# A change to a kernel

A Trainium2 kernel in Tile for eight cores. Each change is traced through the code before it is run; then its result is given, and at the end why.

## The inputs

From the reference program:

~~~python
D_MODEL = 1024
BATCH = 1
SEQ = 2048
DEPTH = 1
D_MIX = D_MODEL
HEAD_DIM = 64
W_A = D_MIX // 4
W_B = D_MIX // 4
W_C = D_MIX - W_A - W_B
N_HEADS_A = W_A // HEAD_DIM
N_Q_HEADS = W_C // HEAD_DIM
GQA_GROUP = 4
N_KV_HEADS = N_Q_HEADS // GQA_GROUP
KV_W = N_KV_HEADS * HEAD_DIM
CHUNK = 128
CONV_WIDTH = 31
CONV_PAD = CONV_WIDTH // 2
WINDOW = 128
BLOCK = 128
N_BUCKETS = 32
MAX_DISTANCE = 128
LN_EPS = 1e-5
NEG_INF = -1e30
DEEPNORM_ALPHA = (2 * DEPTH) ** 0.25
DEEPNORM_BETA = (8 * DEPTH) ** -0.25
SPLITS = (W_A, W_A, W_A,
          W_B, W_B, W_B,
          W_C, KV_W, KV_W, W_C)
D_IN = 3 * W_A + 3 * W_B + 2 * W_C + 2 * KV_W
kernel_name = 'hybrid_gmlp_conformer_swa_deepnorm'
_drawn_inputs = setup_float32
def setup_float32(seed: int = 0) -> dict:
    key = jax.random.key(0)
    ks = jax.random.split(key, 20)
    f32 = jnp.float32
    nrm = lambda k, shape: jax.random.normal(k, shape, f32)
    return {
        'x': nrm(ks[0], (BATCH, SEQ, D_MODEL)),
        'ln_in_g': 1.0 + 0.05 * nrm(ks[1], (D_MODEL,)),
        'ln_in_b': 0.02 * nrm(ks[2], (D_MODEL,)),
        'w_in': nrm(ks[3], (DEPTH, D_MODEL, D_IN)) * D_MODEL ** -0.5,
        'gmlp_ln_g': 1.0 + 0.05 * nrm(ks[4], (DEPTH, W_A)),
        'gmlp_ln_b': 0.02 * nrm(ks[5], (DEPTH, W_A)),
        'w_spatial': nrm(ks[6], (DEPTH, N_HEADS_A, CHUNK, CHUNK)) * CHUNK ** -0.5,
        'b_spatial': 1.0 + 0.1 * nrm(ks[7], (DEPTH, N_HEADS_A, CHUNK)),
        'conv_w': nrm(ks[8], (DEPTH, CONV_WIDTH, W_B)) * CONV_WIDTH ** -0.5,
        'conv_b': 0.02 * nrm(ks[9], (DEPTH, W_B)),
        'conv_ln_g': 1.0 + 0.05 * nrm(ks[10], (DEPTH, W_B)),
        'conv_ln_b': 0.02 * nrm(ks[11], (DEPTH, W_B)),
        'attn_sink': 0.5 * nrm(ks[12], (DEPTH, N_Q_HEADS)),
        'rel_bias': 0.5 * nrm(ks[13], (N_BUCKETS, N_Q_HEADS)),
        'w_out': nrm(ks[14], (DEPTH, D_MIX, D_MODEL)) * (D_MIX ** -0.5) * DEEPNORM_BETA,
        'post_ln_g': 1.0 + 0.05 * nrm(ks[15], (DEPTH, D_MODEL)),
        'post_ln_b': 0.02 * nrm(ks[16], (DEPTH, D_MODEL)),
    }
def setup_float32(seed=0):
    import zlib
    import numpy as np
    out = dict(_drawn_inputs(seed))
    spreads = {}
    factors = {'gmlp_ln_g': 8.0,
     'gmlp_ln_b': 45.328,
     'b_spatial': 5.95,
     'conv_b': 8.0,
     'conv_ln_g': 8.0,
     'conv_ln_b': 43.067,
     'attn_sink': 64.0,
     'rel_bias': 5.396,
     'post_ln_b': 2.861}
    for name, (base, spread) in spreads.items():
        noise = np.random.default_rng([zlib.crc32(name.encode()), seed]).standard_normal(out[name].shape)
        drawn = base * np.exp(spread * noise) if base else spread * noise
        out[name] = __import__('jax').numpy.asarray(drawn.astype(out[name].dtype))
    for name, factor in factors.items():
        out[name] = (out[name] * factor).astype(out[name].dtype)
    return out
def setup_inputs():
    return {k: jnp.asarray(v).astype(jnp.bfloat16) for k, v in setup_float32(0).items()}
~~~

## The kernel

This version passes the check below. Lines that stand in the diff are not repeated here, as marked.

~~~python
import math
import ml_dtypes
import numpy as np
import concourse.bass as bass
from concourse import mybir
from concourse.libnrt import PhysicalAddress, get_dma_mask_from_physical, logical_to_physical_core_id
F32 = mybir.dt.float32
# ... lines 8 to 19 stand in the diff
        b = n
    else:
        v = np.float32(np.log(np.float32(n) / np.float32(8.0))) / np.float32(math.log(128 / 8)) * np.float32(8)
        b = min(8 + int(v), 15)
    return b + (16 if rel > 0 else 0)
def kernel(tc, ins, outs):
    nc = tc.nc
    out = outs[0]
    x = ins["x"][0]
    w_in = ins["w_in"][0]
# ... lines 30 to 36 stand in the diff
    c_bf = nc.inline_tensor(c_np.astype(bf), name="cmat")
    oh = np.zeros((32, 512), np.float32)
    ml = np.zeros((8, 512), np.float32)
    for j in range(511):
        rel = j - 255
        if abs(rel) <= 128:
            oh[_bucket(rel), j] = 1.0
        else:
# ... lines 45 to 118 stand in the diff
        nc.sync.dma_start(out=wo[64:128, 4:8, :], in_=w_out[768:1024].rearrange("(k p) n -> p k n", p=64))
# ... lines 120 to 392 stand in the diff
~~~

## The check

Each version is built for the chip and then run in the instruction-level simulator with its race detector on. The run must end, and the outputs must be finite and agree with the reference within bounds. A version can fail by a data race, a semaphore race, a deadlock, NaN or inf, wrong values, a read of memory that it has not written, or a refusal by the build. The simulator fills memory that was never written with NaN and refuses most reads of bytes that still belong to an earlier tile. Tile gives a tile its slot at its first write; tiles of one tag take their slots in the order in which the code first writes them, while other ready work may be reordered; a deadlock over slots is found when the kernel is built.

## Change 1, to the kernel above

~~~diff
--- before.py
+++ after.py
@@ -8,12 +8,13 @@
 BF = mybir.dt.bfloat16
 ACT = mybir.ActivationFunctionType
 OP = mybir.AluOpType
-AX = mybir.AxisListType
 NEG = -1e30
 EPS = 1e-5
 ALPHA = 2.0 ** 0.25
+SP = mybir.EngineType.SP
+POOL = mybir.EngineType.Pool
 def input_shard_spec():
-    return {}
+    return {"x": (None, ("core_a", "core_b", "hbm"), None)}
 def _bucket(rel):
     n = abs(rel)
     if n < 8:
@@ -30,7 +31,7 @@
     w_out = ins["w_out"][0]
     bf = ml_dtypes.bfloat16
     ident_np = np.eye(128, dtype=np.float32)
-    c_np = np.zeros((128, 384), np.float32)
+    c_np = np.zeros((128, 288), np.float32)
     c_np[:, 0:128] = ident_np
     c_np[:, 128:256] = ident_np[:, ::-1]
     c_np[:, 256:288] = np.tile(np.eye(32, dtype=np.float32), (4, 1))
@@ -45,74 +46,168 @@
             ml[:, j] = NEG
     ml[:, 511] = NEG
     oh_d = nc.inline_tensor(oh.astype(bf), name="onehot")
-    ml_d = nc.inline_tensor(ml.astype(np.float32), name="maskline")
-    fl = np.zeros((8, 128, 4), np.float32)
-    fl[0, :, 0] = NEG
-    fl[7, :, 1] = NEG
-    fl[:, :, 2:4] = 1.0
-    fl[0, :, 2] = 0.0
-    fl[7, :, 3] = 0.0
-    fl_d = nc.inline_tensor(fl, name="flags")
+    ml_d = nc.inline_tensor(ml.astype(bf), name="maskline")
     with (
         tc.sbuf_pool(name="sb", bufs=1) as sb,
         tc.sbuf_pool(name="wk", bufs=2) as wk,
         tc.psum_pool(name="ps", bufs=1) as ps,
-        tc.dram_pool(name="dr", bufs=1) if False else tc.tile_pool(name="dr", bufs=1, space=bass.MemoryType.DRAM) as dr,
+        tc.tile_pool(name="dr", bufs=1, space=bass.MemoryType.DRAM) as dr,
+        tc.manual_schedule(engines={SP}),
     ):
         def ptile(tag, bufs, shape, dt=F32):
             return ps.tile(shape, dt, name=tag, tag=tag, bufs=bufs)
         def pA(shape, dt=F32):
-            return ptile("pA", 4, shape, dt)
-        pid = nc.sync.partition_id()
-        xs = sb.tile([128, 4, 1024], BF, name="xs")
-        xv = x.rearrange("(n p) d -> n p d", p=128)
-        tl = [(pid * 2 + 15) % 16, pid * 2, pid * 2 + 1, (pid * 2 + 2) % 16]
-        for i in (1, 2, 0, 3):
-            nc.sync.dma_start(out=xs[:, i, :], in_=xv[bass.ds(tl[i], 1)].rearrange("o p d -> p (o d)"))
-        cm = sb.tile([128, 384], BF, name="cm")
-        nc.scalar.dma_start(out=cm[:], in_=c_bf[:, :])
-        ident = cm[:, 0:128]
-        jrev = cm[:, 128:256]
-        eye32 = cm[:, 256:288]
+            return ptile("pA", 3, shape, dt)
+        mm = nc.tensor.matmul
+        xs = sb.tile([128, 2, 1024], BF, name="xs")
+        for i in range(2):
+            nc.sync.dma_start(out=xs[:, i, :], in_=x[i * 128:(i + 1) * 128, :])
+        cm = sb.tile([128, 288], BF, name="cm")
+        oht = sb.tile([32, 512], BF, name="oht")
+        mlt = sb.tile([8, 512], BF, name="mlt")
+        rb = sb.tile([32, 8], BF, name="rb")
         vrow = sb.tile([32, 128], BF, name="vrow")
         nc.vector.memset(vrow[:], 0.0)
+        nc.scalar.dma_start(out=oht[:], in_=oh_d[:, :])
+        nc.scalar.dma_start(out=rb[:], in_=ins["rel_bias"][:, :])
+        nc.scalar.dma_start(out=mlt[:], in_=ml_d[:, :])
+        nc.scalar.dma_start(out=cm[:], in_=c_bf[:, :])
         nc.scalar.dma_start(out=vrow[0:8, :], in_=ins["ln_in_g"].rearrange("(k p) -> k p", p=128))
         nc.scalar.dma_start(out=vrow[8:16, :], in_=ins["ln_in_b"].rearrange("(k p) -> k p", p=128))
         nc.scalar.dma_start(out=vrow[16:18, :], in_=ins["conv_b"][0].rearrange("(k p) -> k p", p=128))
         nc.scalar.dma_start(out=vrow[18:20, :], in_=ins["conv_ln_g"][0].rearrange("(k p) -> k p", p=128))
         nc.scalar.dma_start(out=vrow[20:22, :], in_=ins["conv_ln_b"][0].rearrange("(k p) -> k p", p=128))
-        nc.scalar.dma_start(out=vrow[22:26, :], in_=ins["b_spatial"][0])
+        ident = cm[:, 0:128]
+        jrev = cm[:, 128:256]
+        eye32 = cm[:, 256:288]
         wt = sb.tile([128, 8, 2816], BF, name="wt")
         wv = w_in.rearrange("(k p) n -> p k n", p=128)
         def wload(a, b):
             nc.sync.dma_start(out=wt[:, :, a:b], in_=wv[:, :, a:b])
+        wload(2048, 2304)
+        zt0 = sb.tile([128, 1], F32, name="zt0")
+        nc.vector.memset(zt0[:], 0.0)
+        gl0 = sb.tile([128, 1], BF, name="gl0")
+        nc.scalar.activation(gl0[:], zt0[:], ACT.Gelu_apprx_tanh)
+        mhalf = sb.tile([128, 2], F32, name="mhalf")
+        nc.gpsimd.memset(mhalf[:], -0.5)
+        ones = sb.tile([128, 128], BF, name="ones")
+        nc.gpsimd.memset(ones[:], 1.0 / 256.0)
+        one1 = sb.tile([128, 128], BF, name="one1")
+        nc.gpsimd.memset(one1[:], 1.0)
+        wl = sb.tile([8, 8, 4, 32], BF, name="wl")
+        nc.gpsimd.memset(wl[:].rearrange("u g s c -> u (g s c)").bitcast(F32), 0.0)
+        kvy = sb.tile([128, 4, 288], BF, name="kvy")
+        for b in (0, 3):
+            nc.gpsimd.memset(kvy[:, b, :], 0.0)
+            nc.gpsimd.memset(kvy[:, b, 287:288], NEG)
+        nc.gpsimd.memset(kvy[:, 1:3, 286:288], 0.0)
+        pl = pA([8, 512])
+        mm(pl[:], lhsT=rb[:], rhs=oht[:], start=True, stop=True)
+        lin = sb.tile([8, 512], BF, name="lin")
+        nc.vector.tensor_tensor(lin[:], pl[:], mlt[:], op=OP.add)
+        lind = dr.tile([8, 512], BF, name="lind")
+        nc.sync.dma_start(out=lind[:], in_=lin[:])
+        wload(768, 1280)
         wload(0, 512)
-        oht = sb.tile([32, 512], BF, name="oht")
-        nc.scalar.dma_start(out=oht[:], in_=oh_d[:, :])
-        mlt = sb.tile([8, 512], F32, name="mlt")
-        nc.scalar.dma_start(out=mlt[:], in_=ml_d[:, :])
-        rb = sb.tile([32, 8], BF, name="rb")
-        nc.scalar.dma_start(out=rb[:], in_=ins["rel_bias"][:, :])
-        flg = sb.tile([128, 4], F32, name="flg")
-        nc.sync.dma_start(out=flg[:], in_=fl_d[bass.ds(pid, 1)].rearrange("o p f -> p (o f)"))
-        wload(1536, 2304)
+        bt = sb.tile([128, 8, 640], BF, name="bt")
+        la = lind[:]
+        nc.sync.dma_start(out=bt[:, :, 128:512], in_=bass.AP(la.tensor, la.offset, [[1, 128], [512, 8], [1, 384]]))
         sink = sb.tile([128, 8], BF, name="sink")
-        nc.scalar.dma_start(out=sink[:], in_=ins["attn_sink"][0].partition_broadcast(128))
+        nc.sync.dma_start(out=sink[:], in_=ins["attn_sink"][0].partition_broadcast(128))
+        wload(1536, 2048)
+        bsr = sb.tile([1, 4, 128], BF, name="bsr")
+        nc.sync.dma_start(out=bsr[:], in_=ins["b_spatial"][:, :, :])
         wsr = sb.tile([128, 4, 128], BF, name="wsr")
-        nc.scalar.dma_start(out=wsr[:], in_=ins["w_spatial"][0].rearrange("h i j -> i h j"))
+        nc.sync.dma_start(out=wsr[:], in_=ins["w_spatial"][0].rearrange("h i j -> i h j"))
         gAb = sb.tile([128, 2, 256], BF, name="gAb")
-        nc.scalar.dma_start(out=gAb[:, 0, :], in_=ins["gmlp_ln_g"][0].partition_broadcast(128))
-        nc.scalar.dma_start(out=gAb[:, 1, :], in_=ins["gmlp_ln_b"][0].partition_broadcast(128))
-        wl = sb.tile([8, 8, 4, 32], BF, name="wl")
-        nc.vector.memset(wl[:], 0.0)
+        nc.sync.dma_start(out=gAb[:, 0, :], in_=ins["gmlp_ln_g"][0].partition_broadcast(128))
+        nc.sync.dma_start(out=gAb[:, 1, :], in_=ins["gmlp_ln_b"][0].partition_broadcast(128))
         cw = ins["conv_w"][0]
         for s in range(4):
             nu = 8 if s < 3 else 7
-            nc.scalar.dma_start(out=wl[0:nu, :, s, :], in_=cw[s::4].rearrange("u (g c) -> u g c", c=32))
-        wload(768, 1280)
+            nc.sync.dma_start(out=wl[0:nu, :, s, :], in_=cw[s::4].rearrange("u (g c) -> u g c", c=32))
         wload(2304, 2816)
+        xh = sb.tile([128, 2, 1024], BF, name="xh")
+        xT = sb.tile([128, 8, 256], BF, name="xT")
+        def rstd_of(var_ap, n, tag, eps=EPS):
+            v = wk.tile([128, n], F32, name=tag + "v")
+            nc.vector.tensor_scalar(v[:], var_ap, eps, None, op0=OP.add)
+            r = wk.tile([128, n], F32, name=tag + "r")
+            nc.gpsimd.tensor_tensor(r[:], v[:], mhalf[:, 0:n], op=OP.pow)
+            return r
+        pv = pA([128, 32], BF)
+        nc.tensor.transpose(pv[:], vrow[:], ident[0:32, 0:32])
+        fv = sb.tile([128, 32], F32, name="fv")
+        nc.vector.tensor_copy(fv[:], pv[:])
+        for i in range(2):
+            st = wk.tile([128, 2, 6], F32, name="st")
+            for h in range(2):
+                nc.vector.bn_stats(st[:, h, :], xs[:, i, h * 512:(h + 1) * 512])
+            mv = wk.tile([128, 2], F32, name="mv")
+            nc.vector.bn_aggr(mv[:], st[:])
+            r = rstd_of(mv[:, 1:2], 1, "ln")
+            nc.vector.tensor_scalar(xh[:, i, :], xs[:, i, :], mv[:, 0:1], r[:, 0:1], op0=OP.subtract, op1=OP.mult)
+            pt = pA([128, 8, 128], BF)
+            for k in range(8):
+                nc.tensor.transpose(pt[:, k, :], xh[:, i, k * 128:(k + 1) * 128], ident)
+            for k in range(8):
+                o = xT[:, k, i * 128:(i + 1) * 128]
+                if k in (1, 4, 6):
+                    nc.scalar.activation(o, pt[:, k, :], ACT.Identity, bias=fv[:, 8 + k:9 + k], scale=fv[:, k:k + 1])
+                else:
+                    nc.vector.tensor_scalar(o, pt[:, k, :], fv[:, k:k + 1], fv[:, 8 + k:9 + k], op0=OP.mult, op1=OP.add)
+        pvv = pA([128, 2, 128])
+        for i in range(2):
+            for k in range(8):
+                mm(pvv[:, i, :], lhsT=xT[:, k, i * 128:(i + 1) * 128], rhs=wt[:, k, 2176:2304], start=(k == 0), stop=(k == 7))
+        nc.scalar.copy(kvy[:, 1:3, 128:256], pvv[:])
+        pk = pA([128, 2, 128])
+        for k in range(8):
+            mm(pk[:].rearrange("p a b -> p (a b)"), lhsT=wt[:, k, 2048:2176], rhs=xT[:, k, :], start=(k == 0), stop=(k == 7))
+        nc.vector.tensor_copy(kvy[:, 1:3, 0:128], pk[:])
+        def fproj(w0):
+            p = pA([128, 2, 256])
+            for ct in range(2):
+                for k in range(8):
+                    mm(p[:, ct, :], lhsT=wt[:, k, w0 + ct * 128:w0 + ct * 128 + 128], rhs=xT[:, k, :], start=(k == 0), stop=(k == 7))
+            return p
+        y = sb.tile([128, 2, 288], BF, name="y")
+        nc.vector.memset(y[:, :, 286:288], 0.0)
+        pb = fproj(1024)
+        pa = fproj(768)
+        thb = wk.tile([128, 2, 256], BF, name="tha")
+        nc.scalar.activation(thb[:], pb[:], ACT.Tanh, scale=0.5)
+        nc.vector.scalar_tensor_tensor(y[:, :, 15:271], thb[:], 1.0, pa[:], op0=OP.add, op1=OP.mult)
+        nc.gpsimd.tensor_copy(kvy[:, 1, 256:286].rearrange("p (a b) -> p a b", a=2), y[:, :, 15:30])
+        nc.gpsimd.tensor_copy(kvy[:, 2, 256:286].rearrange("p (a b) -> p a b", a=2), y[:, :, 256:271])
+        halo = [kvy[:, 0, :], kvy[:, 3, :]]
+        with tc.collective(replica_groups=[list(range(8))], shared_outs=halo, sems=1, alternate_barrier_sems=True) as cc:
+            for arm in tc.SwitchCoreId([POOL]):
+                rk = arm.logical % 8
+                base = arm.logical - rk
+                ph = [logical_to_physical_core_id(base + q, arm.node_id_4, trn_type="TRN2") for q in range(8)]
+                inc = 0
+                for nb, dst, src in ((rk - 1, 0, 1), (rk + 1, 3, 2)):
+                    if 0 <= nb < 8:
+                        pa_ = PhysicalAddress.from_phys(ph[nb], node_id=arm.node_id_4)
+                        cc.remote_dma(kvy[:, dst, :], kvy[:, src, :], remote_sem=cc.sems[0], pid=pa_.pnc, routing_id=pa_.rid,
+                                      dma_engine_mask=get_dma_mask_from_physical(arm.pa.phys, ph[nb]))
+                        inc += bin(get_dma_mask_from_physical(ph[nb], ph[rk])).count("1")
+                cc.wait_inc(cc.sems[0], inc, acquire=halo)
+        nc.gpsimd.tensor_copy(y[:, :, 0:15], kvy[:, 3, 256:286].rearrange("p (a b) -> p a b", a=2))
+        nc.gpsimd.tensor_copy(y[:, :, 271:286], kvy[:, 0, 256:286].rearrange("p (a b) -> p a b", a=2))
+        flg = sb.tile([128, 2], F32, name="flg")
+        nc.gpsimd.tensor_copy(flg[:, 0:1], kvy[:, 0, 287:288])
+        nc.gpsimd.tensor_copy(flg[:, 1:2], kvy[:, 3, 287:288])
+        yd = dr.tile([256, 288], BF, name="yd")
+        nc.sync.dma_start(out=yd[:].rearrange("(t p) n -> p t n", p=128), in_=y[:])
         wload(512, 768)
         wload(1280, 1536)
+        y4 = sb.tile([128, 8, 284], BF, name="y4")
+        ya_ = yd[:]
+        for s in range(4):
+            nc.sync.dma_start(out=y4[32 * s:32 * s + 32], in_=bass.AP(ya_.tensor, ya_.offset + s, [[288, 32], [288 * 32, 8], [1, 284]]))
         wo = sb.tile([128, 8, 1024], BF, name="wo")
         nc.sync.dma_start(out=wo[:, 0:4, :], in_=w_out[0:512].rearrange("(k p) n -> p k n", p=128))
         nc.sync.dma_start(out=wo[0:64, 4:8, :], in_=w_out[512:768].rearrange("(k p) n -> p k n", p=64))
@@ -120,273 +215,217 @@
         gpb = sb.tile([128, 2, 1024], BF, name="gpb")
         nc.sync.dma_start(out=gpb[:, 0, :], in_=ins["post_ln_g"][0].partition_broadcast(128))
         nc.sync.dma_start(out=gpb[:, 1, :], in_=ins["post_ln_b"][0].partition_broadcast(128))
-        mhalf = sb.tile([128, 256], F32, name="mhalf")
-        nc.gpsimd.memset(mhalf[:], -0.5)
-        ones = sb.tile([128, 128], BF, name="ones")
-        nc.gpsimd.memset(ones[:], 1.0 / 256.0)
-        ots = []
-        for c in range(2):
-            t = sb.tile([128, 8, 1024], BF, name=f"ot{c}")
-            nc.gpsimd.memset(t[:].rearrange("p r d -> p (r d)").bitcast(F32), 0.0)
-            ots.append(t)
-        xh = sb.tile([128, 4, 1024], BF, name="xh")
-        xT = sb.tile([128, 8, 512], BF, name="xT")
-        def rstd_of(var_ap, shape, tag, eps=EPS):
-            v = wk.tile(shape, F32, name=tag + "v")
-            nc.vector.tensor_scalar(v[:], var_ap, eps, None, op0=OP.add)
-            r = wk.tile(shape, F32, name=tag + "r")
-            nc.gpsimd.tensor_tensor(r[:], v[:], mhalf[:, 0:shape[1]], op=OP.pow)
-            return r
-        def ln_tile(i):
-            st = wk.tile([128, 2, 6], F32, name="st")
-            for h in range(2):
-                nc.vector.bn_stats(st[:, h, :], xs[:, i, h * 512:(h + 1) * 512])
-            mv = wk.tile([128, 2], F32, name="mv")
-            nc.vector.bn_aggr(mv[:], st[:])
-            r = rstd_of(mv[:, 1:2], [128, 1], "ln")
-            nc.vector.tensor_scalar(xh[:, i, :], xs[:, i, :], mv[:, 0:1], r[:, 0:1], op0=OP.subtract, op1=OP.mult)
-        pv = pA([128, 32], BF)
-        nc.tensor.transpose(pv[:], vrow[:], ident[0:32, 0:32])
-        fv = sb.tile([128, 32], F32, name="fv")
-        nc.vector.tensor_copy(fv[:], pv[:])
-        def xpose(tiles, dst):
-            for k0 in (0, 4):
-                pt = pA([128, 4, 256], BF)
-                for k in range(4):
-                    for j, i in enumerate(tiles):
-                        nc.tensor.transpose(pt[:, k, j * 128:(j + 1) * 128], xh[:, i, (k0 + k) * 128:(k0 + k + 1) * 128], ident)
-                for k in range(4):
-                    kk = k0 + k
-                    o = dst(kk)
-                    i_ = pt[:, k, :]
-                    if len(o.shape) == 3:
-                        i_ = i_.rearrange("p (a b) -> p a b", a=2)
-                    if k % 2 == 0:
-                        nc.vector.tensor_scalar(o, i_, fv[:, kk:kk + 1], fv[:, 8 + kk:9 + kk], op0=OP.mult, op1=OP.add)
-                    else:
-                        nc.scalar.activation(o, i_, ACT.Identity, bias=fv[:, 8 + kk:9 + kk], scale=fv[:, kk:kk + 1])
-        ln_tile(1)
-        ln_tile(2)
-        xpose([1, 2], lambda k: xT[:, k, 128:384])
-        ln_tile(0)
-        ln_tile(3)
-        xpose([0, 3], lambda k: xT[:, k, :].rearrange("p (a b) -> p a b", a=4)[:, 0:4:3, :])
-        ug = sb.tile([128, 2, 512], BF, name="ug")
-        for c in range(2):
-            pu = pA([128, 512])
-            for k in range(8):
-                nc.tensor.matmul(pu[:], lhsT=xT[:, k, 128 + c * 128:256 + c * 128], rhs=wt[:, k, 0:512], start=(k == 0), stop=(k == 7))
-            nc.scalar.activation(ug[:, c, :], pu[:], ACT.Gelu_apprx_tanh)
-        pl = pA([8, 512])
-        nc.tensor.matmul(pl[:], lhsT=rb[:], rhs=oht[:], start=True, stop=True)
-        lin = sb.tile([8, 512], BF, name="lin")
-        nc.vector.tensor_tensor(lin[:], pl[:], mlt[:], op=OP.add)
-        lind = dr.tile([8, 512], BF, name="lind")
-        nc.sync.dma_start(out=lind[:], in_=lin[:])
-        bt = sb.tile([128, 2, 8, 384], BF, name="bt")
-        la = lind[:]
-        for c in range(2):
-            nc.sync.dma_start(out=bt[:, c, :, :], in_=bass.AP(la.tensor, la.offset, [[1, 128], [512, 8], [1, 384]]))
-        nc.gpsimd.tensor_scalar(bt[:, 0, :, 0:128], bt[:, 0, :, 0:128], flg[:, 0:1], None, op0=OP.add)
-        nc.gpsimd.tensor_scalar(bt[:, 1, :, 256:384], bt[:, 1, :, 256:384], flg[:, 1:2], None, op0=OP.add)
-        nsink = sb.tile([128, 8], F32, name="nsink")
-        nc.vector.tensor_scalar(nsink[:], sink[:], -1.0, None, op0=OP.mult)
-        kT = sb.tile([128, 512], BF, name="kT")
-        pk = pA([128, 512])
-        for k in range(8):
-            nc.tensor.matmul(pk[:], lhsT=wt[:, k, 2048:2176], rhs=xT[:, k, :], start=(k == 0), stop=(k == 7))
-        nc.vector.tensor_copy(kT[:], pk[:])
+        pu = fproj(0)
+        ug = sb.tile([128, 2, 256], BF, name="ug")
+        nc.scalar.activation(ug[:], pu[:], ACT.Gelu_apprx_tanh)
+        pav = pA([128, 2, 256])
+        av = sb.tile([128, 2, 256], BF, name="av")
+        for c in range(2):
+            for k in range(8):
+                mm(pav[:, c, :], lhsT=xT[:, k, c * 128:(c + 1) * 128], rhs=wt[:, k, 256:512], start=(k == 0), stop=(k == 7))
+        nc.scalar.activation(av[:], pav[:], ACT.Gelu_apprx_tanh)
         qT = sb.tile([128, 4, 2, 128], BF, name="qT")
         for t in range(4):
             pq = pA([128, 2, 128])
             for k in range(8):
                 for g in range(2):
                     w0 = 1536 + 256 * g + 64 * t
-                    nc.tensor.matmul(pq[64 * g:64 * g + 64].rearrange("p a b -> p (a b)"), lhsT=wt[:, k, w0:w0 + 64], rhs=xT[:, k, 128:384],
-                                     start=(k == 0), stop=(k == 7), tile_position=(0, 64 * g), skip_group_check=True)
+                    mm(pq[64 * g:64 * g + 64].rearrange("p a b -> p (a b)"), lhsT=wt[:, k, w0:w0 + 64], rhs=xT[:, k, :],
+                       start=(k == 0), stop=(k == 7), tile_position=(0, 64 * g), skip_group_check=True)
             nc.scalar.activation(qT[:, t, :, ::-1], pq[:], ACT.Copy, scale=0.125)
-        v_sb = sb.tile([128, 4, 128], BF, name="v_sb")
-        pvv = pA([128, 4, 128])
-        for i in range(4):
-            for k in range(8):
-                nc.tensor.matmul(pvv[:, i, :], lhsT=xT[:, k, i * 128:(i + 1) * 128], rhs=wt[:, k, 2176:2304], start=(k == 0), stop=(k == 7))
-        nc.vector.tensor_copy(v_sb[:], pvv[:])
-        y = sb.tile([128, 2, 288], BF, name="y")
-        nc.vector.memset(y[:, :, 286:288], 0.0)
+        nsink = sb.tile([128, 8], F32, name="nsink")
+        nc.vector.tensor_scalar(nsink[:], sink[:], -1.0, None, op0=OP.mult)
+        sh = []
+        for h in range(8):
+            t = sb.tile([128, 385], F32, name=f"sh{h}")
+            nc.gpsimd.tensor_copy(t[:, 384:385], nsink[:, h:h + 1])
+            sh.append(t)
+        nc.vector.tensor_scalar(bt[:, :, 512:640], bt[:, :, 128:256], flg[:, 1:2], None, op0=OP.add)
+        nc.vector.tensor_scalar(bt[:, :, 0:128], bt[:, :, 384:512], flg[:, 0:1], None, op0=OP.add)
+        yT = sb.tile([128, 8, 256], BF, name="yT")
+        cgs = sb.tile([128, 4, 256], BF, name="cgs")
+        def cgate(t):
+            pg = pA([128, 256])
+            for k in range(8):
+                for g in range(2):
+                    w0 = 2304 + 256 * g + 64 * t
+                    mm(pg[64 * g:64 * g + 64, :], lhsT=wt[:, k, w0:w0 + 64], rhs=xT[:, k, :],
+                       start=(k == 0), stop=(k == 7), tile_position=(0, 64 * g), skip_group_check=True)
+            th = wk.tile([128, 256], BF, name="thg")
+            nc.scalar.activation(th[:], pg[:], ACT.Tanh, scale=0.5)
+            nc.vector.scalar_tensor_tensor(cgs[:, t, :], th[:], 1.0, pg[:], op0=OP.add, op1=OP.mult)
+        def attn(c, t):
+            w0 = 1 if c == 0 else 0
+            b0 = 256 if c == 0 else 0
+            nm = wk.tile([128, 2], F32, name="nm", bufs=4)
+            rs = wk.tile([128, 2], F32, name="rs", bufs=4)
+            p_sb = wk.tile([128, 2, 385], BF, name="p_sb", bufs=3)
+            for g in range(2):
+                h = t + 4 * g
+                pss = ptile("pS", 2, [128, 3, 128])
+                mm(pss[:], lhsT=qT[64 * g:64 * g + 64, t, c, :], rhs=kvy[64 * g:64 * g + 64, w0:w0 + 3, 0:128], start=True, stop=True)
+                nc.vector.tensor_tensor_reduce(sh[h][:, 0:384], pss[:].rearrange("p a b -> p (a b)"), bt[:, h, b0:b0 + 384], -1.0, nsink[:, h:h + 1], OP.add, OP.min, nm[:, g:g + 1])
+                nc.scalar.activation(p_sb[:, g, :], sh[h][:], ACT.Exp, bias=nm[:, g:g + 1], scale=-1.0, accum_out=rs[:, g:g + 1])
+            rc = wk.tile([128, 2], F32, name="rc", bufs=4)
+            nc.vector.reciprocal(rc[:], rs[:])
+            pTs = wk.tile([128, 2, 3, 128], BF, name="pTs", bufs=2)
+            for g in range(2):
+                dg = wk.tile([128, 128], BF, name="dg", bufs=4)
+                nc.vector.tensor_scalar(dg[:], jrev, rc[:, g:g + 1], None, op0=OP.mult)
+                pT = ptile("pT", 2, [128, 3, 128])
+                for kb in range(3):
+                    mm(pT[:, kb, :], lhsT=p_sb[:, g, kb * 128:(kb + 1) * 128], rhs=dg[:], start=True, stop=True)
+                if g == 0:
+                    nc.vector.tensor_copy(pTs[:, g], pT[:])
+                else:
+                    nc.scalar.copy(pTs[:, g], pT[:])
+            po = ptile("pO", 1, [128, 128])
+            for kb in range(3):
+                for g in range(2):
+                    mm(po[64 * g:64 * g + 64, :], lhsT=kvy[:, w0 + kb, 128 + 64 * g:192 + 64 * g], rhs=pTs[:, g, kb, :],
+                       start=(kb == 0), stop=(kb == 2), tile_position=(0, 64 * g), skip_group_check=True)
+            nc.vector.scalar_tensor_tensor(yT[:, 4 + t, c * 128:(c + 1) * 128], po[:], 0.5 / ALPHA, cgs[:, t, c * 128:(c + 1) * 128], op0=OP.mult, op1=OP.mult)
+        ots = []
+        for c in range(2):
+            t = sb.tile([128, 8, 1024], BF, name=f"ot{c}")
+            for q in range(8):
+                nc.gpsimd.memset(t[:, q, :].bitcast(F32), 0.0)
+            ots.append(t)
+        for t in range(4):
+            attn(0, t)
+            cgate(t)
+        agT = sb.tile([128, 2, 256], BF, name="agT")
+        def gate(w0, dst):
+            pg = fproj(w0)
+            th = wk.tile([128, 2, 256], BF, name="tha")
+            nc.scalar.activation(th[:], pg[:], ACT.Tanh, scale=0.5)
+            nc.vector.scalar_tensor_tensor(dst[:], th[:], 1.0, pg[:], op0=OP.add, op1=OP.mult)
+        gate(512, agT)
+        gu = sb.tile([128, 2, 256], BF, name="gu")
+        nc.gpsimd.tensor_tensor(gu[:], ug[:], agT[:], op=OP.mult)
+        pws = pA([128, 4, 128], BF)
+        for h in range(4):
+            nc.tensor.transpose(pws[:, h, :], wsr[:, h, :], ident)
+        wsT = sb.tile([128, 4, 128], BF, name="wsT")
+        nc.scalar.copy(wsT[:], pws[:])
+        mvA = sb.tile([128, 2, 2], F32, name="mvA")
+        for c in range(2):
+            st = wk.tile([128, 6], F32, name="stv")
+            nc.vector.bn_stats(st[:], av[:, c, :])
+            nc.vector.bn_aggr(mvA[:, c, :], st[:])
+        rA = rstd_of(mvA[:, :, 1], 2, "lv")
+        vg = sb.tile([128, 2, 256], BF, name="vg")
+        for c in range(2):
+            nc.vector.tensor_scalar(vg[:, c, :], av[:, c, :], mvA[:, c, 0:1], rA[:, c:c + 1], op0=OP.subtract, op1=OP.mult)
+        nc.gpsimd.tensor_tensor(vg[:], vg[:], gAb[:, 0:1, :].to_broadcast([128, 2, 256]), op=OP.mult)
+        nc.gpsimd.tensor_tensor(vg[:], vg[:], gAb[:, 1:2, :].to_broadcast([128, 2, 256]), op=OP.add)
+        psp = pA([128, 2, 256])
         for ct in range(2):
-            pa = pA([128, 512])
-            pb = pA([128, 512])
-            for k in range(8):
-                nc.tensor.matmul(pb[:, 0:286], lhsT=wt[:, k, 1024 + ct * 128:1152 + ct * 128], rhs=xT[:, k, 113:399], start=(k == 0), stop=(k == 7))
-            for k in range(8):
-                nc.tensor.matmul(pa[:, 0:286], lhsT=wt[:, k, 768 + ct * 128:896 + ct * 128], rhs=xT[:, k, 113:399], start=(k == 0), stop=(k == 7))
-            th = wk.tile([128, 286], BF, name="thb")
-            nc.scalar.activation(th[:], pb[:, 0:286], ACT.Tanh, scale=0.5)
-            nc.vector.scalar_tensor_tensor(y[:, ct, 0:286], th[:], 1.0, pa[:, 0:286], op0=OP.add, op1=OP.mult)
-        nc.vector.tensor_scalar(y[:, :, 0:15], y[:, :, 0:15], flg[:, 2:3], None, op0=OP.mult)
-        nc.vector.tensor_scalar(y[:, :, 271:286], y[:, :, 271:286], flg[:, 3:4], None, op0=OP.mult)
-        yd = dr.tile([256, 288], BF, name="yd")
-        nc.sync.dma_start(out=yd[:].rearrange("(t p) n -> p t n", p=128), in_=y[:])
-        y4 = sb.tile([128, 8, 284], BF, name="y4")
-        ya_ = yd[:]
-        for s in range(4):
-            nc.sync.dma_start(out=y4[32 * s:32 * s + 32], in_=bass.AP(ya_.tensor, ya_.offset + s, [[288, 32], [288 * 32, 8], [1, 284]]))
+            for c in range(2):
+                for hf in range(2):
+                    h = 2 * ct + hf
+                    o = psp[64 * hf:64 * hf + 64, ct, c * 128:(c + 1) * 128]
+                    mm(o, lhsT=vg[:, c, h * 64:(h + 1) * 64], rhs=wsT[:, h, :], start=True, stop=False, tile_position=(0, 64 * hf), skip_group_check=True)
+                    mm(o, lhsT=one1[0:1, 0:64], rhs=bsr[0:1, h, :], start=False, stop=True, tile_position=(0, 64 * hf), skip_group_check=True)
+        nc.vector.scalar_tensor_tensor(yT[:, 0:2, :], psp[:], 0.5 / ALPHA, gu[:], op0=OP.mult, op1=OP.mult)
+        bgT = sb.tile([128, 2, 256], BF, name="bgT")
+        gate(1280, bgT)
         pw = pA([128, 8, 8], BF)
         for g in range(8):
             nc.tensor.transpose(pw[:, g, :], wl[:, g].rearrange("u s c -> u (s c)"), ident[0:8, 0:8])
         wcol = sb.tile([128, 64], BF, name="wcol")
         nc.vector.tensor_scalar(wcol[:], pw[:].rearrange("p g u -> p (g u)"), 0.5, None, op0=OP.mult)
         w4 = sb.tile([128, 64, 32], BF, name="w4")
-        nc.gpsimd.tensor_tensor(w4[:], wcol[:].unsqueeze(2).to_broadcast([128, 64, 32]), eye32.unsqueeze(1).to_broadcast([128, 64, 32]), op=OP.mult)
-        yT = sb.tile([128, 8, 256], BF, name="yT")
-        cgs = sb.tile([128, 4, 256], BF, name="cgs")
-        for t in range(4):
-            pg = pA([128, 256])
-            for k in range(8):
-                for g in range(2):
-                    w0 = 2304 + 256 * g + 64 * t
-                    nc.tensor.matmul(pg[64 * g:64 * g + 64, :], lhsT=wt[:, k, w0:w0 + 64], rhs=xT[:, k, 128:384],
-                                     start=(k == 0), stop=(k == 7), tile_position=(0, 64 * g), skip_group_check=True)
-            th = wk.tile([128, 256], BF, name="thg")
-            nc.scalar.activation(th[:], pg[:], ACT.Tanh, scale=0.5)
-            nc.vector.scalar_tensor_tensor(cgs[:, t, :], th[:], 1.0, pg[:], op0=OP.add, op1=OP.mult)
-        agb = sb.tile([128, 2, 256], BF, name="agb")
-        pg = pA([128, 2, 256])
-        for c in range(2):
-            for k in range(8):
-                nc.tensor.matmul(pg[:, c, :], lhsT=xT[:, k, 128 + c * 128:256 + c * 128], rhs=wt[:, k, 512:768], start=(k == 0), stop=(k == 7))
-        th = wk.tile([128, 2, 256], BF, name="tha")
-        nc.scalar.activation(th[:], pg[:], ACT.Tanh, scale=0.5)
-        nc.vector.scalar_tensor_tensor(agb[:], th[:], 1.0, pg[:], op0=OP.add, op1=OP.mult)
-        bgs = sb.tile([128, 2, 256], BF, name="bgs")
-        pg = pA([128, 2, 256])
-        for ct in range(2):
-            for k in range(8):
-                nc.tensor.matmul(pg[:, ct, :], lhsT=wt[:, k, 1280 + ct * 128:1408 + ct * 128], rhs=xT[:, k, 128:384], start=(k == 0), stop=(k == 7))
-        th = wk.tile([128, 2, 256], BF, name="tha")
-        nc.scalar.activation(th[:], pg[:], ACT.Tanh, scale=0.5)
-        nc.vector.scalar_tensor_tensor(bgs[:], th[:], 1.0, pg[:], op0=OP.add, op1=OP.mult)
-        pws = pA([128, 4, 128], BF)
-        for h in range(4):
-            nc.tensor.transpose(pws[:, h, :], wsr[:, h, :], ident)
-        wsT = sb.tile([128, 4, 128], BF, name="wsT")
-        nc.scalar.copy(wsT[:], pws[:])
-        for c in range(2):
-            st = wk.tile([128, 6], F32, name="stv")
-            nc.vector.bn_stats(st[:], ug[:, c, 256:512])
-            mv = wk.tile([128, 2], F32, name="mvv")
-            nc.vector.bn_aggr(mv[:], st[:])
-            r = rstd_of(mv[:, 1:2], [128, 1], "lv")
-            vh = wk.tile([128, 256], BF, name="vh")
-            nc.vector.tensor_scalar(vh[:], ug[:, c, 256:512], mv[:, 0:1], r[:, 0:1], op0=OP.subtract, op1=OP.mult)
-            vg = wk.tile([128, 256], BF, name="vg")
-            nc.gpsimd.tensor_tensor(vg[:], vh[:], gAb[:, 0, :], op=OP.mult)
-            nc.gpsimd.tensor_tensor(vg[:], vg[:], gAb[:, 1, :], op=OP.add)
-            psp = pA([128, 4, 64])
-            for h in range(4):
-                nc.tensor.matmul(psp[:, h, :], lhsT=wsT[:, h, :], rhs=vg[:, h * 64:(h + 1) * 64], start=True, stop=True)
-            t1 = wk.tile([128, 4, 64], BF, name="t1")
-            nc.vector.tensor_tensor(t1[:], psp[:], fv[:, 22:26].unsqueeze(2).to_broadcast([128, 4, 64]), op=OP.add)
-            gu = wk.tile([128, 256], BF, name="gu")
-            nc.gpsimd.tensor_tensor(gu[:], ug[:, c, 0:256], agb[:, c, :], op=OP.mult)
-            ya = wk.tile([128, 256], BF, name="ya")
-            nc.vector.tensor_tensor(ya[:], t1[:].rearrange("p h d -> p (h d)"), gu[:], op=OP.mult)
-            pya = pA([128, 2, 128], BF)
-            for j in range(2):
-                nc.tensor.transpose(pya[:, j, :], ya[:, j * 128:(j + 1) * 128], ident)
-            nc.vector.tensor_scalar(yT[:, 0:2, c * 128:(c + 1) * 128], pya[:], 0.5 / ALPHA, None, op0=OP.mult)
+        for q in range(4):
+            qs = slice(q * 16, q * 16 + 16)
+            nc.gpsimd.tensor_tensor(w4[:, qs, :], wcol[:, qs].unsqueeze(2).to_broadcast([128, 16, 32]), eye32.unsqueeze(1).to_broadcast([128, 16, 32]), op=OP.mult)
         pc = pA([128, 2, 256])
         for ct in range(2):
             for u in range(8):
                 for i in range(4):
                     g = ct * 4 + i
-                    nc.tensor.matmul(pc[32 * i:32 * i + 32, ct, :], lhsT=w4[:, g * 8 + u, :], rhs=y4[:, g, 4 * u:4 * u + 256],
-                                     start=(u == 0), stop=(u == 7), tile_position=(0, 32 * i), skip_group_check=True)
+                    mm(pc[32 * i:32 * i + 32, ct, :], lhsT=w4[:, g * 8 + u, :], rhs=y4[:, g, 4 * u:4 * u + 256],
+                       start=(u == 0), stop=(u == 7), tile_position=(0, 32 * i), skip_group_check=True)
         cv = sb.tile([128, 2, 256], BF, name="cv")
         for ct in range(2):
             nc.scalar.activation(cv[:, ct, :], pc[:, ct, :], ACT.Identity, bias=fv[:, 16 + ct:17 + ct])
         pm = pA([128, 256])
         for ct in range(2):
-            nc.tensor.matmul(pm[:], lhsT=ones[:], rhs=cv[:, ct, :], start=(ct == 0), stop=(ct == 1))
+            mm(pm[:], lhsT=ones[:], rhs=cv[:, ct, :], start=(ct == 0), stop=(ct == 1))
         cc_ = sb.tile([128, 2, 256], BF, name="cc_")
         nc.vector.tensor_tensor(cc_[:], cv[:], pm[:].unsqueeze(1).to_broadcast([128, 2, 256]), op=OP.subtract)
         sq = sb.tile([128, 2, 256], BF, name="sq")
         nc.scalar.activation(sq[:], cc_[:], ACT.Square)
-        pvr = pA([128, 256])
-        for ct in range(2):
-            nc.tensor.matmul(pvr[:], lhsT=ones[:], rhs=sq[:, ct, :], start=(ct == 0), stop=(ct == 1))
-        r = rstd_of(pvr[:], [128, 256], "cvr")
+        pvr = pA([128, 2])
+        for c in range(2):
+            for ct in range(2):
+                mm(pvr[:, c:c + 1], lhsT=sq[:, ct, c * 128:(c + 1) * 128], rhs=ones[:, 0:1], start=(ct == 0), stop=(ct == 1))
+        rB = rstd_of(pvr[:], 2, "cvr")
+        dB = sb.tile([128, 2, 128], BF, name="dB")
+        for c in range(2):
+            nc.vector.tensor_scalar(dB[:, c, :], ident, rB[:, c:c + 1], None, op0=OP.mult)
+        prb = pA([128, 256])
+        mm(prb[:], lhsT=one1[:], rhs=dB[:].rearrange("p a b -> p (a b)"), start=True, stop=True)
         cn = sb.tile([128, 2, 256], BF, name="cn")
-        nc.vector.tensor_tensor(cn[:], cc_[:], r[:].unsqueeze(1).to_broadcast([128, 2, 256]), op=OP.mult)
+        nc.vector.tensor_tensor(cn[:], cc_[:], prb[:].unsqueeze(1).to_broadcast([128, 2, 256]), op=OP.mult)
+        gbB = sb.tile([128, 4], F32, name="gbB")
+        nc.vector.tensor_scalar(gbB[:], fv[:, 18:22], 0.25 / ALPHA, None, op0=OP.mult)
         zb = sb.tile([128, 2, 256], BF, name="zb")
         for ct in range(2):
-            nc.vector.tensor_scalar(zb[:, ct, :], cn[:, ct, :], fv[:, 18 + ct:19 + ct], fv[:, 20 + ct:21 + ct], op0=OP.mult, op1=OP.add)
+            nc.vector.tensor_scalar(zb[:, ct, :], cn[:, ct, :], gbB[:, ct:ct + 1], gbB[:, 2 + ct:3 + ct], op0=OP.mult, op1=OP.add)
         th = wk.tile([128, 2, 256], BF, name="tha")
-        nc.scalar.activation(th[:], zb[:], ACT.Tanh, scale=0.5)
+        nc.scalar.activation(th[:], zb[:], ACT.Tanh, scale=2.0 * ALPHA)
         sz = sb.tile([128, 2, 256], BF, name="sz")
         nc.vector.scalar_tensor_tensor(sz[:], th[:], 1.0, zb[:], op0=OP.add, op1=OP.mult)
-        nc.vector.scalar_tensor_tensor(yT[:, 2:4, :], sz[:], 0.25 / ALPHA, bgs[:], op0=OP.mult, op1=OP.mult)
-        with tc.collective(replica_groups=[list(range(8))], shared_outs=[t[:] for t in ots], sems=2) as cc:
-            for c in range(2):
-                for t in range(4):
-                    sms = []
-                    nm = wk.tile([128, 2], F32, name="nm", bufs=4)
-                    rs = wk.tile([128, 2], F32, name="rs", bufs=4)
-                    p_sb = wk.tile([128, 2, 385], BF, name="p_sb", bufs=2)
-                    for g in range(2):
-                        h = t + 4 * g
-                        pss = ptile("pS", 2, [128, 384])
-                        nc.tensor.matmul(pss[:], lhsT=qT[64 * g:64 * g + 64, t, c, :], rhs=kT[64 * g:64 * g + 64, c * 128:c * 128 + 384], start=True, stop=True)
-                        s_sb = wk.tile([128, 385], F32, name="s_sb", bufs=3)
-                        nc.gpsimd.tensor_copy(s_sb[:, 384:385], nsink[:, h:h + 1])
-                        nc.vector.tensor_tensor_reduce(s_sb[:, 0:384], pss[:], bt[:, c, h, :], -1.0, nsink[:, h:h + 1], OP.add, OP.min, nm[:, g:g + 1])
-                        nc.scalar.activation(p_sb[:, g, :], s_sb[:], ACT.Exp, bias=nm[:, g:g + 1], scale=-1.0, accum_out=rs[:, g:g + 1])
-                    rc = wk.tile([128, 2], F32, name="rc", bufs=4)
-                    nc.vector.reciprocal(rc[:], rs[:])
-                    pTs = wk.tile([128, 2, 3, 128], BF, name="pTs", bufs=2)
-                    for g in range(2):
-                        dg = wk.tile([128, 128], BF, name="dg", bufs=4)
-                        nc.vector.tensor_scalar(dg[:], jrev, rc[:, g:g + 1], None, op0=OP.mult)
-                        pT = ptile("pT", 1, [128, 3, 128])
-                        for kb in range(3):
-                            nc.tensor.matmul(pT[:, kb, :], lhsT=p_sb[:, g, kb * 128:(kb + 1) * 128], rhs=dg[:], start=True, stop=True)
-                        if g == 0:
-                            nc.vector.tensor_copy(pTs[:, g], pT[:])
-                        else:
-                            nc.scalar.copy(pTs[:, g], pT[:])
-                    po = ptile("pO", 1, [128, 128])
-                    for kb in range(3):
-                        for g in range(2):
-                            nc.tensor.matmul(po[64 * g:64 * g + 64, :], lhsT=v_sb[:, c + kb, 64 * g:64 * g + 64], rhs=pTs[:, g, kb, :],
-                                             start=(kb == 0), stop=(kb == 2), tile_position=(0, 64 * g), skip_group_check=True)
-                    nc.vector.scalar_tensor_tensor(yT[:, 4 + t, c * 128:(c + 1) * 128], po[:], 0.5 / ALPHA, cgs[:, t, c * 128:(c + 1) * 128], op0=OP.mult, op1=OP.mult)
-                st = wk.tile([128, 2, 6], F32, name="stz")
-                pz = []
+        nc.vector.tensor_tensor(yT[:, 2:4, :], sz[:], bgT[:], op=OP.mult)
+        def outproj(c):
+            pz = []
+            for n in range(2):
+                pzn = pA([128, 512])
+                pz.append(pzn)
+                for k in range(4):
+                    mm(pzn[:], lhsT=yT[:, k, c * 128:(c + 1) * 128], rhs=wo[:, k, n * 512:(n + 1) * 512], start=(k == 0), stop=False, skip_group_check=True)
+                for k in range(4):
+                    mm(pzn[:, k * 128:(k + 1) * 128], lhsT=xT[:, 4 * n + k, c * 128:(c + 1) * 128], rhs=ident, start=False, stop=False, skip_group_check=True)
+            for k in range(4, 8):
                 for n in range(2):
-                    pzn = pA([128, 512])
-                    pz.append(pzn)
-                    for k in range(8):
-                        nc.tensor.matmul(pzn[:], lhsT=yT[:, k, c * 128:(c + 1) * 128], rhs=wo[:, k, n * 512:(n + 1) * 512], start=(k == 0), stop=False, skip_group_check=True)
-                    for k in range(4):
-                        nc.tensor.matmul(pzn[:, k * 128:(k + 1) * 128], lhsT=xT[:, 4 * n + k, 128 + c * 128:256 + c * 128], rhs=ident, start=False, stop=(k == 3), skip_group_check=True)
-                    nc.vector.bn_stats(st[:, n, :], pzn[:])
-                mv = wk.tile([128, 2], F32, name="mvz")
-                nc.vector.bn_aggr(mv[:], st[:])
-                r = rstd_of(mv[:, 1:2], [128, 1], "lz", eps=EPS / (ALPHA * ALPHA))
-                zo = sb.tile([128, 1024], BF, name=f"zo{c}")
-                for n in range(2):
-                    sl = slice(n * 512, (n + 1) * 512)
-                    zt = wk.tile([128, 512], BF, name="zt")
-                    nc.vector.scalar_tensor_tensor(zt[:], pz[n][:], mv[:, 0:1], gpb[:, 0, sl], op0=OP.subtract, op1=OP.mult)
-                    nc.vector.scalar_tensor_tensor(zo[:, sl], zt[:], r[:, 0:1], gpb[:, 1, sl], op0=OP.mult, op1=OP.add)
-                for arm in tc.SwitchCoreId([mybir.EngineType.Pool]):
+                    mm(pz[n][:], lhsT=yT[:, k, c * 128:(c + 1) * 128], rhs=wo[:, k, n * 512:(n + 1) * 512], start=False, stop=(k == 7), skip_group_check=True)
+            st = wk.tile([128, 2, 6], F32, name="stz")
+            for n in range(2):
+                nc.vector.bn_stats(st[:, n, :], pz[n][:])
+            mv = wk.tile([128, 2], F32, name="mvz")
+            nc.vector.bn_aggr(mv[:], st[:])
+            r = rstd_of(mv[:, 1:2], 1, "lz", eps=EPS / (ALPHA * ALPHA))
+            nmr = wk.tile([128, 1], F32, name="nmr")
+            nc.vector.scalar_tensor_tensor(nmr[:], mv[:, 0:1], -1.0, r[:], op0=OP.mult, op1=OP.mult)
+            zo = sb.tile([128, 1024], BF, name=f"zo{c}")
+            zt = wk.tile([128, 512], BF, name="zt")
+            nc.scalar.activation(zt[:], pz[1][:], ACT.Identity, bias=nmr[:, 0:1], scale=r[:, 0:1])
+            zu = wk.tile([128, 512], BF, name="zu")
+            nc.vector.scalar_tensor_tensor(zu[:], pz[0][:], mv[:, 0:1], gpb[:, 0, 0:512], op0=OP.subtract, op1=OP.mult)
+            nc.vector.scalar_tensor_tensor(zo[:, 0:512], zu[:], r[:, 0:1], gpb[:, 1, 0:512], op0=OP.mult, op1=OP.add)
+            zw = wk.tile([128, 512], BF, name="zw")
+            nc.vector.tensor_tensor(zw[:], zt[:], gpb[:, 0, 512:1024], op=OP.mult)
+            nc.vector.tensor_tensor(zo[:, 512:1024], zw[:], gpb[:, 1, 512:1024], op=OP.add)
+            return zo
+        ov = out[0].rearrange("(r c p) d -> p r c d", p=128, c=2)
+        with tc.collective(replica_groups=[list(range(8))], shared_outs=[t[:] for t in ots], sems=3, alternate_barrier_sems=True) as cc:
+            def send(zo, c, a, b, sem):
+                for arm in tc.SwitchCoreId([POOL]):
                     rk = arm.logical % 8
                     base = arm.logical - rk
                     ph = [logical_to_physical_core_id(base + q, arm.node_id_4, trn_type="TRN2") for q in range(8)]
                     dst = PhysicalAddress.from_phys(ph[0], node_id=arm.node_id_4)
-                    cc.remote_dma(ots[c][:, rk, :], zo[:], remote_sem=cc.sems[c], pid=dst.pnc, routing_id=dst.rid,
+                    cc.remote_dma(ots[c][:, rk, a:b], zo[:, a:b], remote_sem=sem, pid=dst.pnc, routing_id=dst.rid,
                                   dma_engine_mask=get_dma_mask_from_physical(arm.pa.phys, ph[0]))
                     if rk == 0:
                         inc = sum(bin(get_dma_mask_from_physical(q, ph[0])).count("1") for q in ph)
-                        cc.wait_inc(cc.sems[c], inc, acquire=[ots[c][:]])
-                nc.sync.dma_start(out=out[0].rearrange("(r c p) d -> p r c d", p=128, c=2)[:, :, c, :], in_=ots[c][:])
+                        cc.wait_inc(sem, inc, acquire=[ots[c][:, :, a:b]])
+                nc.sync.dma_start(out=ov[:, :, c, a:b], in_=ots[c][:, :, a:b])
+            zo = outproj(0)
+            send(zo, 0, 0, 1024, cc.sems[0])
+            for t in range(4):
+                attn(1, t)
+            zo = outproj(1)
+            send(zo, 1, 0, 512, cc.sems[1])
+            send(zo, 1, 512, 1024, cc.sems[2])
~~~

### Trace

1. Hunks in order.
 - Header: `AX` is dropped, `SP` and `POOL` are added, and `x` is sharded on its sequence axis.
 - Constants: `cmat` goes to 288 columns, `maskline` to bf16, and the `flags` table goes.
 - Pools: `pA` goes to 3 buffers, and SP gets a manual schedule.
 - Loads: `xs` holds two tiles; new tiles are `mhalf`, `ones`, `one1`, `kvy`, `bsr` and a `bt` of 640 columns.
 - Front: LN, `pvv`, `pk` and `y` now cover only own tokens.
 - Halo collective: `kvy` slots 0 and 3, one semaphore.
 - `flg` now comes from `kvy` column 287; `yd`, `y4` and the late `wload`s follow.
 - Middle: `ug`, `av`, `qT`, `sh`, `bt` edges, `cgs`, `cgate`, `attn`, `ots`.
 - Branches A and B: gates, `psp` with bias matmul, `pvr` transposed, `prb`.
 - Output: `outproj`, `send` with three semaphores.

2. PSUM banks: `pA` 3, `pS` 2, `pT` 2, `pO` 1 make 8. The widest tiles, `[128, 2, 256]` F32 and `[128, 8, 128]` BF, are 2048 bytes each, one bank. `outproj` holds two `pA` tiles of three. The sum is exactly the 8 banks that the Trainium skill's PSUM page gives.

3. Halo direction. `((rk - 1, 0, 1), (rk + 1, 3, 2))` sends own block 1 to the left core's slot 0, and own block 2 to the right core's slot 3. So does slot 0 hold the wrong side? On a receiver, slot 0 is the right neighbour's first tile and slot 3 the left neighbour's last. `attn` with c=0 takes w0=1, slots 1, 2, 3 = centre, right, left, and bias columns 256:640. The load puts left at 128:256, centre at 256:384, right at 384:512; 512:640 is left plus `flg[:, 1:2]`. That is centre, right, left. With c=1, slots 0, 1, 2 = right, left, centre, against 0:384 = right plus flag, left, centre. Both agree, and `y[:, :, 0:15]` takes slot 3 and `y[:, :, 271:286]` slot 0, also consistent.

4. Edge cores. On core 0 slot 3 receives nothing; its memset gives zeros with `NEG` at column 287, so `flg[:, 1:2]` masks the left. On core 7 slot 0 does the same for the right. Sent blocks carry 0 at 286:288 from the memset of `kvy[:, 1:3, 286:288]`. Columns 0:128, 128:256 and 256:286 of slots 1 and 2 are written by `pk`, `pvv` and the `y` copies before the send. Every sent byte has a writer.

5. Halo semaphore. On core 3, `inc` adds the masks from 2 to 3 and from 4 to 3; on core 0 only from 1. One wait covers the full total of both senders, so an intermediate count, against which the DMA page of the Trainium skill warns, is never used. `halo` is declared as shared output, and the wait acquires it.

6. SP order: `lind` is stored after `lin`, whose inputs come on the scalar queue; `bt` reads `lind` afterwards; `yd` follows the collective; the output stores come last. Does anything before the collective need an SP transfer issued after it? Columns 2048:2304 and 768:1280 of `wt` are loaded earlier, and 512:768 and 1280:1536 feed only later gates. No cycle appears.

7. New matmul forms. `psp`: for each ct, c and hf, a start matmul is followed at once by the K=1 bias matmul on `one1[0:1, 0:64]` and `bsr[0:1, h, :]`. The next start clears bits only after that group is complete. `pvr` columns finish one after the other as well. `outproj` starts only at k=0 on each bank, and the identity and k=4..7 matmuls accumulate. Scale check: `gbB` carries 0.25/ALPHA, and tanh scale 2·ALPHA gives back 0.5·z. These close arithmetically.

8. `attn` and `cgs`. Is every input of `attn(0, 0)` written beforehand? `qT` yes, `kvy` yes, `bt` edges yes, `sh[h][:, 384:385]` yes. The last line of `attn` is `nc.vector.scalar_tensor_tensor(yT[:, 4 + t, c * 128:(c + 1) * 128], po[:], 0.5 / ALPHA, cgs[:, t, c * 128:(c + 1) * 128], ...)`. The only writer of `cgs` is in `cgate`: `nc.vector.scalar_tensor_tensor(cgs[:, t, :], th[:], 1.0, pg[:], ...)`. The defs themselves run nothing.

9. The calls are `for t in range(4):` with `attn(0, t)` and then `cgate(t)`. First trip: `attn(0, 0)` reads `cgs[:, 0, 0:128]`, while no instruction has written any byte of `cgs`. Then `cgate(0)` writes `cgs[:, 0, :]`. Trip t=2: `cgs[:, 0]` and `cgs[:, 1]` are written, but `attn(0, 2)` reads `cgs[:, 2, 0:128]`, not yet written. Last trip, t=3: the same for `cgs[:, 3, 0:128]`. No earlier `cgate` call stands in the diff; the removed block with the old `cgs` loop stood before attention.

10. Could scheduling mend it? Dependencies follow program order: the read comes first, so `cgate(0)`'s write is at most a write after a read, held behind it. Both are Vector instructions too. The tile gets its slot at its first write, so at the first read `cgs` has no slot and no data. `attn(1, t)` comes after all four `cgate` calls and is sound, but c=0 is not.

11. Remaining: `send` uses three distinct semaphores, each waited at its full sum on core 0; `ots` is cleared before the collective. The sharding's core order against `arm.logical % 8` cannot be settled from the printed lines.

12. Forecast: the read of `cgs` in `attn(0, 0)` precedes every write on every schedule. It should be met as a read of a tile never written, at build or at the first run, before NaN could reach an output. Nothing else found ranks with it.

Verdict before the run: it reads memory that it has not written, or goes out of bounds (chance of passing: 4 in 100).

### Result

The version read memory that it had not written, or went out of bounds.

~~~text
concourse.bass_interp.WorkerFailure: Worker process crashed during simulation: 1 (exit code 1), 2 (exit code 1), 3 (exit code 1), 4 (exit code 1), 5 (exit code 1), 6 (exit code 1), 7 (exit code 1), 8 (exit code 1)
Worker 1 raised RuntimeError: Attempt to read data for sbuf tensor cgs_1865 (id: 56) accessed memory that's uninitialized
(The other workers' errors are in this exception's `raised`, and on stderr.)
~~~

## Trying a fix

Steps 9 and 10 found this fault: `cgs_1865` in the message is the tile `cgs`, and "uninitialized" is worker 1's read of it in `attn(0, t)` before `cgate(t)` has written that slice. A repair must put the write of each slice before its read.

~~~diff
--- before.py
+++ after.py
@@ -293,6 +293,6 @@
             ots.append(t)
         for t in range(4):
+            cgate(t)
             attn(0, t)
-            cgate(t)
         agT = sb.tile([128, 2, 256], BF, name="agT")
         def gate(w0, dst):
~~~

Each trip now writes `cgs[:, t, :]` in full before `attn(0, t)` reads its first 128 columns, and `attn(1, t)` still comes later. `cgate` takes one `pA` tile and releases it within the call, so bank and SBUF totals stay the same and no slot wait closes a cycle. The remaining risk is a second fault that the crash hid: the shard order of `x` against `arm.logical % 8`, or a race around the halo. The printed lines show neither. Chance of passing: 86 in 100.

The patched version passed the check.

The run confirms that swapping the two calls cures the fault in the simulator, and shows no second fault behind it; the patched version was not run on a chip. The swap keeps the helpers and the rest of the change. It gives up only the place of `attn(0, t)` ahead of its own gate in code order. A loop of four `cgate` calls before the attention loop is another place to mend (not run).

## Why change 1 failed

The rule comes from the check's statement: a version can fail by a read of memory that it has not written. Dependencies are traced in code order, so a later write can only be ordered behind the read. In the kernel before the change, a loop filled `cgs` ahead of attention.

A chip would be harmed too: the code has it multiply by whatever bytes lie there, so nothing makes `yT[:, 4:8, 0:128]` come out right (not run).

The trace in hindsight. Steps 8 and 9 decided it. Step 1 has false words: it lists `mhalf` and `ones` among the new tiles, but the removed lines already make both; the change moves them to an earlier place and narrows `mhalf` from 256 columns to 2. Step 10's words that at the first read `cgs` "has no slot" are not what decided it: the build went through, and the run named it as an SBUF tensor whose memory was read; the lack of data is what counted. The patched version settles the doubt of step 11 on core order for the simulator.

To carry over. When a change turns a straight block that fills a tile into a helper function, list the calls in order and check that the filling call precedes the first call that reads each slice.
